# A change to a kernel

A Trainium2 kernel in Tile. Each change is traced through the code before it is run; then its result is given, and at the end why.

## The inputs

From the reference program:

~~~python
D_MODEL = 1024
BATCH = 1
SEQ = 512
DEPTH = 1
CHUNK = 64
N_MEM = 256
HEAD_DIM = 64
D_MIX = D_MODEL
FOX_HEADS = D_MIX // 2 // HEAD_DIM
CHK_HEADS = D_MIX // 2 // HEAD_DIM
D_FOX = FOX_HEADS * HEAD_DIM
D_CHK = CHK_HEADS * HEAD_DIM
LEFT_CHUNKS = 8
BAND = (LEFT_CHUNKS + 1) * CHUNK
MAX_REL = 128
N_REL = 2 * MAX_REL + 1
Q_BLOCK = 128
MEM_HEADS = 4
MEM_HEAD_DIM = D_MODEL // MEM_HEADS
D_FF = 4 * D_MODEL
EPS = 1e-6
D_IN = 3 * D_FOX + FOX_HEADS + 3 * D_CHK
D_MIX_2 = D_MODEL
ATT_HEADS = 8
ATT_KV_HEADS = 2
ATT_HEAD_DIM = 64
WINDOW = 128
ATT_BLOCK = 128
GLA_HEADS = 4
GLA_DK = 64
GLA_DV = 128
GLA_GATE_RANK = 16
GLA_TAU = 16.0
GLA_CHUNK = 64
PEER_HEADS = 8
PEER_QDIM = 256
N_KEYS = 128
N_EXPERTS = N_KEYS * N_KEYS
PEER_TOPK = 16
PEER_BLOCK = 128
NORM_EPS = 1e-6
ATT_Q_W = ATT_HEADS * ATT_HEAD_DIM
ATT_KV_W = ATT_KV_HEADS * ATT_HEAD_DIM
GLA_QK_W = GLA_HEADS * GLA_DK
GLA_V_W = GLA_HEADS * GLA_DV
IN_WIDTH = sum(IN_SIZES)
_drawn_inputs = setup_inputs
def setup_inputs(seed=0):
    out = dict(first_inputs(seed))
    for name, value in second_inputs(seed + 1).items():
        if name != "x":
            out[name + "_2"] = value
    return out
def setup_inputs(seed=0):
    import zlib
    import numpy as np
    out = dict(_drawn_inputs(seed))
    spreads = {}
    factors = {'b_ada_2': 6.126,
     'norm1_w_2': 8.0,
     'attn_sinks_2': 8.0,
     'gla_gate_bias_2': 8.0,
     'gla_norm_w_2': 8.0,
     'norm2_w_2': 8.0,
     'peer_wq_2': 7.655,
     'peer_subkeys_2': 7.643,
     'peer_u_2': 8.0,
     'peer_v_2': 7.606,
     'final_norm_w_2': 2.736}
    for name, (base, spread) in spreads.items():
        noise = np.random.default_rng([zlib.crc32(name.encode()), seed]).standard_normal(out[name].shape)
        drawn = base * np.exp(spread * noise) if base else spread * noise
        out[name] = __import__('jax').numpy.asarray(drawn.astype(out[name].dtype))
    for name, factor in factors.items():
        out[name] = (out[name] * factor).astype(out[name].dtype)
    return out
~~~

## The kernel

This version passes the check below. Parts that the changes do not touch are left out, as marked.

~~~python
from contextlib import ExitStack
import numpy as np
import concourse.bass as bass
import concourse.tile as tile
from concourse import mybir
from concourse.masks import make_identity
F32 = mybir.dt.float32
F32R = mybir.dt.float32r
BF = mybir.dt.bfloat16
I32 = mybir.dt.int32
U32 = mybir.dt.uint32
AF = mybir.ActivationFunctionType
OP = mybir.AluOpType
AX = mybir.AxisListType
PSUM = bass.MemoryType.PSUM
S = 512
D = 1024
NT = S // 128
BIG = 1e30
EPS = 1e-6
class Cols:
    def __init__(self, pool, nt, tag="hT"):
        self.hi = pool.tile([128, nt, 8, 128], F32R, name=tag + "hi")
        self.lo = pool.tile([128, nt, 8, 128], F32R, name=tag + "lo")
    def tile(self, t, k):
        return tuple(x[:, t, k, :] for x in (self.hi, self.lo))
    def span(self, t0, t1, k):
        return tuple(x[:, t0:t1, k, :] for x in (self.hi, self.lo))
class Net:
    def __init__(self, tc, a, out):
        self.tc, self.nc, self.a, self.out = tc, tc.nc, a, out
    BANKS = {"mm": 3, "lg": 2, "pt": 2, "pv": 1}
    def bank(self, tag="mm"):
        return self.psum.tile([128, 512], F32, name=tag, bufs=self.BANKS[tag])
    def pools(self, c, wide, raw, hl, side=None):
        P = lambda name, bufs: c.enter_context(self.tc.tile_pool(reuse_waits="tile", name=name, bufs=bufs, side=side))
        return wide, P("wraw", raw), P("whl", hl)
    def weights(self, src, sub=None):
# ... lines 39 to 41 left out
        raw = raw_p.tile([128, wide], F32, name="wraw")[:, :r * c]
        self.load = nc.sync.dma_start(raw, src.rearrange("p a b -> p (a b)"))
        hi = hl_p.tile([128, wide], F32R, name="whi")[:, :r * c]
        lo = hl_p.tile([128, wide], F32R, name="wlo")[:, :r * c]
# ... lines 46 to 50 left out
    def mm3(self, ps, w, x, start, stop):
        mm = self.nc.tensor.matmul
        mm(ps, w[0], x[0], start=start, stop=False)
        mm(ps, w[0], x[1], start=False, stop=False)
        mm(ps, w[1], x[0], start=False, stop=stop)
    def rsq(self, ms):
        nc = self.nc
        v = self.small.tile([128, 1], F32, name="rv")
        nc.gpsimd.tensor_scalar(v, ms[:, 0:1], EPS, ms[:, 1:2], op0=OP.add, op1=OP.add)
        y = self.small.tile([128, 1], F32, name="ry")
        nc.gpsimd.tensor_tensor(y, v, self.mhalf, op=OP.pow)
        return y
    def bcast_row(self, pool, src, n, name, eng=None, **kw):
        t = pool.tile([128, n], F32, name=name, **kw)
        (eng or self.nc.gpsimd).dma_start(t, bass.AP(tensor=src.tensor, offset=src.offset, ap=[[0, 128], [1, n]]))
        return t
    def square(self, x, ms):
        junk = self.small.tile([128, 512], BF, name="junk", bufs=2)
        self.nc.scalar.activation(junk, x, AF.Square, scale=D ** -0.5, accum_out=ms)
    def norm(self, xt, g, shift=None, out=None, then=None):
        nc = self.nc
        ms = self.small.tile([128, 2], F32, name="ms")
# ... lines 73 to 75 left out
        h = self.row.tile([128, D], F32, name="rowt") if out is None else out
# ... lines 77 to 84 left out
    def to_T(self, h, hT, t):
        nc = self.nc
        for half in range(2):
            pt = self.bank("pt").rearrange("p (a b) -> p a b", a=4)
            for i in range(4):
                d = half * 4 + i
                nc.tensor.transpose(pt[:, i, :], h[:, d * 128:(d + 1) * 128], self.ident)
            k = slice(half * 4, half * 4 + 4)
            nc.scalar.activation(hT.hi[:, t, k, :], pt, AF.Copy)
            nc.vector.tensor_sub(hT.lo[:, t, k, :], pt, hT.hi[:, t, k, :].bitcast(F32))
    def row_hl(self, hT, i, u):
        u = u.rearrange("p (t n) -> p t n", n=128)
        self.nc.scalar.activation(hT.hi[:, :, i, :], u, AF.Copy)
        self.nc.vector.tensor_sub(hT.lo[:, :, i, :], u, hT.hi[:, :, i, :].bitcast(F32))
    def proj_T(self, ws, x, nt, evacs, tags=("mm", "mm")):
        parts = len(ws)
        banks = [[self.bank(tags[n % len(tags)]) for _ in range(2)] for n in range(parts)]
# ... lines 102 to 112 left out
    def flush(self, keep=0):
        while len(self.put_off) > keep:
            self.put_off.pop(0)()
    def proj_rows(self, ws, x, nt, evac):
        for t in range(nt):
            ps = self.bank()
            for kc, w in enumerate(ws):
                n = w[0].shape[2]
                for kk in range(4):
                    k = kc * 4 + kk
                    self.mm3(ps[:, :n], x.tile(t, k), (w[0][:, kk, :], w[1][:, kk, :]), k == 0, k == 7)
            self.flush(1)
            evac(t, ps[:, :n])
    def post(self, ms, halves, xt):
        nc = self.nc
        r = self.rsq(ms)
        for i in range(2):
            sl = slice(i * 512, (i + 1) * 512)
            nc.vector.scalar_tensor_tensor(xt[:, sl], halves[i], r[:, 0:1], xt[:, sl], op0=OP.mult, op1=OP.add)
    def out_proj(self, src, hT, g, then):
        nc = self.nc
        w0 = [self.weights(src[0, 0]), self.weights(src[0, 1])]
        y0 = self.acc.tile([128, NT, 512], F32, name="y0")
        ms = self.small.tile([128, NT, 2], F32, name="msy", bufs=1)
        def first(t, ps):
            self.square(ps, ms[:, t, 0:1])
            nc.vector.tensor_mul(y0[:, t, :], ps, g[:, 0:512])
        self.proj_rows(w0, hT, NT, first)
        w1 = [self.weights(src[1, 0]), self.weights(src[1, 1])]
        def second(t, ps):
            self.square(ps, ms[:, t, 1:2])
            y = self.row.tile([128, D], F32, name="rowt")[:, 0:512]
            nc.vector.tensor_mul(y, ps, g[:, 512:])
            self.post(ms[:, t, :], (y0[:, t, :], y), self.x[:, t, :])
            then(t)
        self.proj_rows(w1, hT, NT, second)
    def softmax(self, p, w, negmax):
        nc = self.nc
        s = self.small.tile([128, 1], F32, name="sum")
        nc.scalar.activation(p, p, AF.Exp, bias=negmax, scale=-1.0, accum_out=s)
        r = self.small.tile([128, 1], F32, name="rsum")
        nc.vector.reciprocal(r, s)
        nc.vector.tensor_scalar(p, p, r[:, 0:1], None, op0=OP.mult)
    def p_T(self, ps, nb, pp):
        nc = self.nc
        pT = pp.tile([128, 8, 128], F32, name="pT", bufs=2)
        blocks = [p[:, n * 128:(n + 1) * 128] for p in ps for n in range(nb)]
        per = 4 if nb in (1, 2, 4) else 3
        for b0 in range(0, 2 * nb, per):
            group = blocks[b0:b0 + per]
            pt = self.bank("pt").rearrange("p (a b) -> p a b", a=4)
            for n, x in enumerate(group):
                nc.tensor.transpose(pt[:, n, :], x, self.ident)
            nc.scalar.activation(pT[:, b0:b0 + len(group), :], pt[:, 0:len(group), :], AF.Copy)
        return pT[:, 0:2 * nb, :].rearrange("p (j n) t -> p j n t", j=2)
    def attention_pair(self, q, k, v, i, addends, ps, pp):
        nc = self.nc
        rows = [slice(64 * j, 64 * j + 64) for j in range(2)]
        for t in range(NT):
# ... lines 172 to 176 left out
            for j in range(2):
                p = pp.tile([128, S], F32, name="p")
                nm = self.small.tile([128, 1], F32, name="nm")
# ... lines 180 to 188 left out
    def add_square(self, y, sqs, n, pool):
        sq = pool.tile([128, S], F32, name="ysq", bufs=3)
        self.nc.scalar.activation(sq, y, AF.Square)
        if n in (0, 3):
            sqs.append(sq)
        else:
            self.nc.gpsimd.tensor_add(sqs[0], sqs[0], sq)
    def norm_yT(self, ys, sqs, g):
        nc = self.nc
        ms = self.bank("lg")
        for n, sq in enumerate(sqs):
            nc.tensor.matmul(ms, self.ones, sq, start=n == 0, stop=n == 1)
        r = self.neg_rsq(ms, 1.0 / 512)
        for n, y in enumerate(ys):
            nc.vector.scalar_tensor_tensor(y, y, g[:, n:n + 1], r, op0=OP.mult, op1=OP.mult)
    def mixer(self, hT):
        nc, a = self.nc, self.a
        with ExitStack() as c:
            big = c.enter_context(self.tc.tile_pool(reuse_waits="tile", name="mixbig", bufs=1))
            qkp = c.enter_context(self.tc.tile_pool(reuse_waits="tile", name="mixqk", bufs=4))
            pp = c.enter_context(self.tc.tile_pool(reuse_waits="tile", name="mixp", bufs=6))
            qk = {}
            v = {}
            def evac(name, ch):
                def f(m, ps):
                    n = name if name[1] == "q" else "k"
                    t = qk[name, ch * 2 + m] = qkp.tile([128, S], F32, name=n, bufs=5 if n == "k" else 4)
                    nc.scalar.activation(t, ps, AF.Copy, scale=-0.125 if name[1] == "q" else 1.0)
                return f
            def q_k(name, ch):
                w = self.weights(a["w_in_qk"][["fq", "fk", "cq", "ck"].index(name) * 2 + ch])
                self.proj_T([w], hT, NT, [evac(name, ch)])
            def val(name, i):
                v[name] = big.tile([128, NT, 512], F32, name=name)
                ws = [self.weights(a["w_in_v"][i, 0]), self.weights(a["w_in_v"][i, 1])]
                self.proj_rows(ws, hT, NT, lambda t, ps: nc.scalar.activation(v[name][:, t, :], ps, AF.Copy))
# ... lines 225 to 228 left out
            ct = big.tile([128, NT, 8], F32, name="ct")
            cs = big.tile([8, S], F32, name="cs")
# ... lines 231 to 234 left out
            gy = big.tile([128, 32], F32, name="gy")[:, 0:8]
# ... lines 236 to 238 left out
            def fox(i):
                def addend(h):
                    cb = self.bcast_row(pp, cs_d[h:h + 1, :], S, "hb", bufs=4)
                    def f(t, w):
                        b = pp.tile([128, S], F32, name="cbias", bufs=4)
                        nc.vector.tensor_scalar(b[:, :w], cb[:, :w], ct[:, t, h:h + 1], None, op0=OP.add)
                        nc.gpsimd.affine_select(out=b[:, w - 128:w], in_=b[:, w - 128:w], pattern=[[-1, 128]],
                                                compare_op=OP.is_ge, fill=BIG, base=0, channel_multiplier=1)
                        return b[:, :w]
                    return f
# ... lines 249 to 253 left out
            def chk(i):
                def addend(h):
                    b = pp.tile([128, S], F32, name="hb", bufs=4)
                    nc.gpsimd.dma_start(b, a["rel"][h])
                    nc.vector.tensor_scalar(b, b, -1.0, None, op0=OP.mult)
                    nc.gpsimd.memset(b[0:64, 448:512], BIG)
                    return lambda t, w: b[:, S - w:]
                ps = self.bank("pv")
                self.attention_pair(qk["cq", i], qk["ck", i], v["cv"], i, [addend(2 * i + j) for j in range(2)],
                                    ps, pp)
                nc.vector.tensor_copy(qk["cq", i], ps)
                self.add_square(qk["cq", i], sqs, i, pp)
# ... lines 266 to 284 left out
    def forget(self, hT, cs, ct):
        nc, a = self.nc, self.a
        pool = self.row
        tile8 = lambda n, dt=F32: pool.tile([128, 8, 128], dt, name="rowt")
        wfr = self.small.tile([128, 8, 8], F32, name="wfr", bufs=1)
# ... lines 290 to 296 left out
        ps = self.bank()
        for k in range(8):
            self.mm3(ps.rearrange("p (t n) -> p t n", n=128), (wf[0][:, k, :], wf[1][:, k, :]), hT.span(0, NT, k), k == 0, k == 7)
        bf = self.small.tile([8, 1], F32, name="bf", bufs=1)
        nc.gpsimd.dma_start(bf, a["b_fgt"].rearrange("o h -> h o"))
        zz = pool.tile([8, 2, S], F32, name="rowt")
# ... lines 303 to 305 left out
        one = self.small.tile([8, 1], F32, name="one8", bufs=1)
        nc.vector.memset(one, 1.0)
        nc.vector.tensor_tensor_scan(cs, one.to_broadcast([8, S]), z, 0.0, op0=OP.mult, op1=OP.add)
# ... lines 309 to 312 left out
    def logsig(self, e, z):
        nc = self.nc
        nc.scalar.activation(e, z, AF.Abs)
        nc.scalar.activation(e, e, AF.Exp, scale=-1.0)
        nc.vector.tensor_scalar(e, e, 1.0, None, op0=OP.add)
        nc.scalar.activation(e, e, AF.Ln)
        nc.vector.scalar_tensor_tensor(z, z, 0.0, e, op0=OP.min, op1=OP.subtract)
    def mem_kv(self, mk_d, mv_d, between):
        nc, a = self.nc, self.a
        g = self.bcast_row(self.gain, a["g_mem_kv"], D, "gain", nc.sync)
        with ExitStack() as c:
            mp = c.enter_context(self.tc.tile_pool(reuse_waits="tile", name="memT", bufs=1))
            mT = Cols(mp, 2, tag="mT")
            for t in range(2):
                m = self.row.tile([128, D], F32, name="rowt")
                nc.sync.dma_start(m, a["mem"][0, t * 128:(t + 1) * 128, :])
                self.to_T(self.norm(m, g, None, m), mT, t)
            mk = mp.tile([128, 8, 256], F32, name="mk")
            mv = mp.tile([128, 2, D], F32, name="mv")
            def evac(ch):
                return lambda m, ps: nc.scalar.activation(mk[:, ch * 2 + m, :], ps, AF.Copy)
# ... lines 334 to 342 left out
    def mem_attention(self, hT, mk, mv):
        nc, a = self.nc, self.a
        with ExitStack() as c:
            big = c.enter_context(self.tc.tile_pool(reuse_waits="tile", name="memq", bufs=1))
            pp = c.enter_context(self.tc.tile_pool(reuse_waits="tile", name="memp", bufs=6))
            ptp = c.enter_context(self.tc.tile_pool(reuse_waits="tile", name="mempt", bufs=2))
            mq = big.tile([128, 8, S], F32, name="mq")
            def evac(ch):
                return lambda m, ps: nc.scalar.activation(mq[:, ch * 2 + m, :], ps, AF.Copy, scale=-1.0 / 16)
# ... lines 352 to 355 left out
            for h in range(4):
                pT = ptp.tile([128, 2, S], F32, name="mpT")
                for t in range(NT):
# ... lines 359 to 362 left out
                    nm = self.small.tile([128, 1], F32, name="nm")
                    nc.vector.tensor_reduce(nm, lg[:, 0:256], axis=AX.X, op=OP.min)
                    p = pp.tile([128, 256], F32, name="mp")
                    s = self.small.tile([128, 1], F32, name="sum")
                    nc.scalar.activation(p, lg[:, 0:256], AF.Exp, bias=nm[:, 0:1], scale=-1.0, accum_out=s)
                    r = self.small.tile([128, 1], F32, name="rsum")
# ... lines 369 to 381 left out
    def feed_forward(self, hT, g, side, then):
        nc, a = self.nc, self.a
        with ExitStack() as c:
            rp = c.enter_context(self.tc.tile_pool(reuse_waits="tile", name="ffr", bufs=2))
            tp = c.enter_context(self.tc.tile_pool(reuse_waits="tile", name="fft", bufs=3))
            ap = c.enter_context(self.tc.tile_pool(reuse_waits="tile", name="ffacc", bufs=1))
            y = ap.tile([128, NT, D], F32, name="ffy")
            ms = self.small.tile([128, NT, 2], F32, name="msy", bufs=1)
            for gr in range(8):
                r = (rp.tile([128, 4, S], F32R, name="rhi"), rp.tile([128, 4, S], F32R, name="rlo"))
                def evac(ch):
                    def f(m, ps):
                        u = tp.tile([128, S], F32, name="ffu")
                        nc.scalar.activation(u, ps, AF.Relu)
                        nc.scalar.activation(u, u, AF.Square)
                        nc.scalar.activation(r[0][:, ch * 2 + m, :], u, AF.Copy)
                        nc.vector.tensor_sub(r[1][:, ch * 2 + m, :], u, r[0][:, ch * 2 + m, :].bitcast(F32))
                    return f
# ... lines 400 to 432 left out
    def modulation(self, mod, pool):
        nc, a = self.nc, self.a
        cs = pool.tile([128, 16], F32, name="cs")[:, 0:8]
        nc.gpsimd.dma_start(cs, a["c_2"].rearrange("o (k p) -> p (o k)", p=128))
        e = pool.tile([128, 16], F32, name="silu")[:, 0:8]
        nc.scalar.activation(e, cs, AF.Exp, scale=-1.0)
        nc.vector.tensor_scalar(e, e, 1.0, None, op0=OP.add)
        nc.vector.reciprocal(e, e)
        nc.vector.tensor_mul(cs, cs, e)
        for n in range(6):
            acc = pool.tile([128, D], F32, name="macc")
            for q in range(4):
                w = pool.tile([128, 2048], F32, name="wada")
                nc.sync.dma_start(w, a["w_ada_2"][n, q])
                for kk in range(2):
                    k = 2 * q + kk
                    wk = w[:, kk * D:(kk + 1) * D]
                    if k == 0:
                        nc.vector.tensor_scalar(acc, wk, cs[:, 0:1], None, op0=OP.mult)
                    else:
                        nc.vector.scalar_tensor_tensor(acc, wk, cs[:, k:k + 1], acc, op0=OP.mult, op1=OP.add)
                if q < 3:
                    yield
            hi = self.row.tile([128, D], F32R, name="rowt")
            nc.scalar.activation(hi, acc, AF.Copy)
            lo = self.row.tile([128, D], F32R, name="rowt")
            nc.gpsimd.tensor_sub(lo, acc, hi.bitcast(F32))
            b = self.row.tile([1, D], F32, name="rowt")
            nc.gpsimd.dma_start(b, a["b_ada_2"][:, n * D:(n + 1) * D])
            for half in range(2):
                sl = slice(half * 512, (half + 1) * 512)
                ps = self.bank("pv")
                nc.tensor.matmul(ps, self.ones_r, hi[:, sl], start=True, stop=False)
                nc.tensor.matmul(ps, self.ones_r, lo[:, sl], start=False, stop=True)
                nc.vector.tensor_add(b[:, sl], ps[0:1, :], b[:, sl])
            nc.gpsimd.dma_start(mod[n:n + 1, :], b)
            yield
    def mod_row(self, mod, n, pool=None):
        return self.bcast_row(pool or self.gain, mod[n:n + 1, :], D, "gain")
    def gla(self, qT, kT, b, v, gnw, outs, big, pp):
        nc = self.nc
        for i in range(2):
            att = pp.tile([128, 2, NT, 128], F32, name="att", bufs=1)
            bi = b[:, i, :]
            for lev in range(-1, 7):
                if lev < 0:
                    ql, kl = qT[i], kT[i]
                else:
                    m = 1 << lev
                    e = pp.tile([128, S], F32, name="ge")
                    bv = bi.rearrange("p (n w) -> p n w", w=2 * m)
                    ev = e.rearrange("p (n w) -> p n w", w=2 * m)
                    nc.gpsimd.tensor_sub(ev, bv, bv[:, :, m - 1:m].to_broadcast([128, S // (2 * m), 2 * m]))
                    nc.scalar.activation(e, e, AF.Abs)
                    nc.scalar.activation(e, e, AF.Exp, scale=-1.0)
                    ql = pp.tile([128, S], F32, name="gql")
                    nc.vector.tensor_mul(ql, qT[i], e)
                    kl = pp.tile([128, S], F32, name="gkl")
                    nc.gpsimd.tensor_mul(kl, kT[i], e)
                pss = [self.bank("mm").rearrange("p (a b) -> p a b", a=NT) for _ in range(2)]
                for t in range(NT):
                    c = slice(t * 128, (t + 1) * 128)
                    for j in range(2):
                        r = slice(64 * j, 64 * j + 64)
                        nc.tensor.matmul(pss[j][:, t, :], kl[r, c], ql[r, c], start=True, stop=True)
                for j, ps in enumerate(pss):
                    if lev < 0:
                        nc.vector.tensor_mul(att[:, j], ps, self.ident[:, None, :].to_broadcast([128, NT, 128]))
                    else:
                        nc.vector.copy_predicated(
                            att[:, j], self.levmask[:, lev:lev + 1, :].to_broadcast([128, NT, 128]), ps)
                yield
            qb = pp.tile([128, S], F32, name="gql")
            nc.scalar.activation(qb, bi, AF.Exp)
            last = bi.rearrange("p (t w) -> p t w", w=128)[:, :, 127:128]
            dec = self.small.tile([128, NT], F32, name="dec", bufs=2)
            nc.scalar.activation(dec[:, :, None], last, AF.Exp)
            nc.vector.tensor_mul(qb, qb, qT[i])
            kd = pp.tile([128, S], F32, name="gkl")
            nc.vector.tensor_sub(kd.rearrange("p (t w) -> p t w", w=128), last.to_broadcast([128, NT, 128]),
                                 bi.rearrange("p (t w) -> p t w", w=128))
            nc.scalar.activation(kd, kd, AF.Exp)
            nc.gpsimd.tensor_mul(kd, kd, kT[i])
            states = pp.tile([128, NT, 128], F32, name="gst", bufs=1)
            kdT = pp.tile([128, NT - 1, 128], F32, name="ge")
            pt = self.bank("pt").rearrange("p (a b) -> p a b", a=4)
            for t in range(NT - 1):
                nc.tensor.transpose(pt[:, t, :], kd[:, t * 128:(t + 1) * 128], self.ident)
            nc.scalar.activation(kdT, pt[:, 0:NT - 1, :], AF.Copy)
            for t in range(NT - 1):
                ps = self.bank("pt")
                nc.tensor.matmul(ps[:, 0:256], kdT[:, t, :], v[:, t, 128 + i * 256:128 + (i + 1) * 256],
                                 start=True, stop=True)
                for j in range(2):
                    r = slice(64 * j, 64 * j + 64)
                    src = ps[r, j * 128:(j + 1) * 128]
                    if t == 0:
                        nc.vector.tensor_copy(states[r, 1, :], src)
                    else:
                        nc.vector.scalar_tensor_tensor(states[r, t + 1, :], states[r, t, :], dec[r, t:t + 1], src,
                                                       op0=OP.mult, op1=OP.add)
            for j in range(2):
                h = 2 * i + j
                r = slice(64 * j, 64 * j + 64)
                ps = self.bank("pv")
                for t in range(NT):
                    c = slice(t * 128, (t + 1) * 128)
                    if t:
                        nc.tensor.matmul(ps[:, c], states[r, t, :], qb[r, c], start=True, stop=False)
                    nc.tensor.matmul(ps[:, c], v[:, t, 128 + h * 128:128 + (h + 1) * 128], att[:, j, t, :],
                                     start=t == 0, stop=True)
                o = big.tile([128, S], F32, name=f"g{'qk'[j]}{i}")
                nc.scalar.activation(o, ps, AF.Copy)
                sq = pp.tile([128, S], F32, name="gkl")
                nc.scalar.activation(sq, o, AF.Square)
                ms = self.bank("lg")
                nc.tensor.matmul(ms, self.ones, sq, start=True, stop=True)
                nc.vector.scalar_tensor_tensor(o, o, gnw[:, 0:1], self.neg_rsq(ms, 1.0 / 128), op0=OP.mult, op1=OP.mult)
                outs.append(o)
                yield
    def silu_times(self, o, g, pp):
        nc = self.nc
        e = pp.tile([128, S], F32, name="ge")
        nc.scalar.activation(e, g, AF.Exp)
        nc.gpsimd.tensor_mul(o, o, g)
        nc.scalar.activation(e, e, AF.Ln, bias=self.one[:, 0:1])
        nc.scalar.activation(e, e, AF.Exp, scale=-1.0)
        nc.vector.tensor_mul(o, o, e)
    def neg_rsq(self, ms, scale):
        nc = self.nc
        vy = self.row.tile([128, 2, S], F32, name="rowt")
        v, y = vy[:, 0, :], vy[:, 1, :]
        nc.scalar.activation(y, ms, AF.Ln, bias=self.eps[:, 0:1], scale=scale)
        nc.scalar.activation(y, y, AF.Exp, scale=-0.5)
        nc.scalar.activation(v, y, AF.Square, scale=(0.5 * scale) ** 0.5)
        nc.vector.scalar_tensor_tensor(v, ms, EPS / scale, v, op0=OP.add, op1=OP.mult)
        nc.vector.scalar_tensor_tensor(y, v, -1.5, y, op0=OP.add, op1=OP.mult)
        return y
    def window(self, heads, qT, kT, v, sink, nsink, pp):
        nc = self.nc
        rows = [slice(64 * j, 64 * j + 64) for j in range(2)]
        for i in heads:
            ps = self.bank("pv")
            for t in range(NT):
                nb = min(t + 1, 2)
                w = nb * 128
                c = slice(t * 128, (t + 1) * 128)
                lgs = [self.bank("lg") for _ in range(2)]
                for j in range(2):
                    nc.tensor.matmul(lgs[j][:, :w], qT[i][rows[j], c], kT[rows[j], (t + 1) * 128 - w:(t + 1) * 128],
                                     start=True, stop=True)
                pt = self.bank("pt").rearrange("p (a b) -> p a b", a=4)
                for j in range(2):
                    h = i + 4 * j
                    p = pp.tile([128, 256], F32, name="wp", bufs=3)
                    mx = self.small.tile([128, 1], F32, name="mx")
                    nc.vector.tensor_tensor_reduce(p[:, :w], lgs[j][:, :w], self.wmask[:, 256 - w:], 1.0, 3e38,
                                                   OP.add, OP.min, mx)
                    nm = self.small.tile([128, 1], F32, name="nm")
                    nc.vector.tensor_scalar(nm, mx, nsink[:, h:h + 1], None, op0=OP.min)
                    s = self.small.tile([128, 1], F32, name="sum")
                    nc.scalar.activation(p[:, :w], p[:, :w], AF.Exp, bias=nm[:, 0:1], scale=-1.0, accum_out=s)
                    es = self.small.tile([128, 1], F32, name="es")
                    nc.scalar.activation(es, sink[:, h:h + 1], AF.Exp, bias=nm[:, 0:1])
                    nc.vector.tensor_add(s, s, es)
                    nc.vector.reciprocal(s, s)
                    nc.vector.tensor_scalar(p[:, :w], p[:, :w], s[:, 0:1], None, op0=OP.mult)
                    for n in range(nb):
                        nc.tensor.transpose(pt[:, j * nb + n, :], p[:, n * 128:(n + 1) * 128], self.ident)
                pT = pp.tile([128, 4, 128], F32, name="wpT")
                nc.scalar.activation(pT[:, 0:2 * nb, :], pt[:, 0:2 * nb, :], AF.Copy)
                for n in range(nb):
                    for j in range(2):
                        nc.tensor.matmul(ps[rows[j], c], v[:, t + 1 - nb + n, j * 64:j * 64 + 64], pT[:, j * nb + n, :],
                                         start=n == 0, stop=n == nb - 1)
                if t == NT - 1:
                    nc.scalar.activation(qT[i], ps, AF.Copy)
                yield
    def mixer2(self, hT):
        nc, a = self.nc, self.a
        with ExitStack() as c:
            big = c.enter_context(self.tc.tile_pool(reuse_waits="tile", name="m2big", bufs=1))
            pp = c.enter_context(self.tc.tile_pool(reuse_waits="tile", name="m2p", bufs=2))
            self.levmask = big.tile([128, 7, 128], U32, name="levmask")
            nc.gpsimd.dma_start(self.levmask, self.levmask_d)
            self.window_mask(big)
            kT = big.tile([128, S], F32, name="akT")
            lru = self.row.tile([16, S + 256], F32, name="rowt")
            lr, up = lru[:, 0:S], lru[:, S:]
            nc.gpsimd.dma_start(up, a["gla_gate_up_2"][0])
            gb = big.tile([128, 2], F32, name="gb")
            nc.gpsimd.dma_start(gb, a["gla_gate_bias_2"].rearrange("o (i p) -> p (o i)", p=128))
            sink = big.tile([128, 24], F32, name="sink")[:, 0:8]
# ... lines 626 to 628 left out
            def keep(names, scale=1.0):
                def evac(m, ps):
                    t = tiles[names[m]] = big.tile([128, S], F32, name=names[m])
                    nc.scalar.activation(t, ps, AF.Copy, scale=scale)
                return evac
            def proj(ch, *args):
                self.proj_T([self.weights(a["w_in_qk_2"][ch])], hT, NT, [keep(*args)])
            def k_lr(m, ps):
                if m == 0:
                    nc.scalar.activation(kT, ps, AF.Copy)
                else:
                    nc.scalar.activation(lr, ps[0:16, :], AF.Copy)
# ... lines 641 to 643 left out
            z = big.tile([128, 2, S], F32, name="b")
            scr = self.row.tile([128, 2, S], F32, name="rowt")
# ... lines 646 to 651 left out
            reset = self.row.tile([128, NT, 128], F32, name="rowt")
# ... lines 653 to 657 left out
            v = big.tile([128, NT, 640], F32, name="v2")
# ... lines 659 to 662 left out
            T = lambda p, n: [tiles[f"{p}{i}"] for i in range(n)]
            nsink = big.tile([128, 24], F32, name="nsink")[:, 0:8]
            nc.vector.tensor_scalar(nsink, sink, -1.0, None, op0=OP.mult)
            gnw = big.tile([128, 1], F32, name="gnw")
# ... lines 667 to 688 left out
    def level_masks(self, out):
        nc = self.nc
        it = self.row.tile([128, 8, 128], I32, name="rowt")
# ... lines 692 to 695 left out
        ft = self.row.tile([128, 8, 128], F32, name="rowt")
# ... lines 697 to 700 left out
        ge = self.row.tile([128, 8, 128], F32, name="rowt")
        for lev in range(8):
            nc.vector.tensor_scalar(ge[:, lev, :], x, float(1 << lev), None, op0=OP.is_ge)
        mask = self.row.tile([128, 8, 128], U32, name="rowt")
        nc.vector.tensor_sub(mask[:, 0:7, :], ge[:, 0:7, :], ge[:, 1:8, :])
        nc.gpsimd.dma_start(out, mask[:, 0:7, :])
    def window_mask(self, pool):
        nc = self.nc
        self.wmask = pool.tile([128, 256], F32, name="wmask")
        nc.gpsimd.memset(self.wmask, 0.0)
        nc.gpsimd.affine_select(out=self.wmask[:, 0:128], in_=self.wmask[:, 0:128], pattern=[[1, 128]],
                                compare_op=OP.is_gt, fill=BIG, base=0, channel_multiplier=-1)
        nc.gpsimd.affine_select(out=self.wmask[:, 128:256], in_=self.wmask[:, 128:256], pattern=[[-1, 128]],
                                compare_op=OP.is_ge, fill=BIG, base=0, channel_multiplier=1)
    def top16(self, x, v, ix, pp, n):
        nc = self.nc
        nc.vector.max(v[:, 0:8], x)
        nc.vector.max_index(ix[:, 0:8], v[:, 0:8], x)
        y = pp.tile([128, n], F32, name=f"rest{n}")
        nc.vector.match_replace(y, v[:, 0:8], x, -3e38)
        nc.vector.max(v[:, 8:16], y)
        nc.vector.max_index(ix[:, 8:16], v[:, 8:16], y)
    def route(self, hT, psum, pk, sel, gates, fill):
        nc, a = self.nc, self.a
        sc0 = pk.tile([128, 16, 128], F32, name="sc0")
        with ExitStack() as c:
            big = c.enter_context(self.tc.tile_pool(reuse_waits="tile", name="rbig", bufs=1))
            pp = c.enter_context(self.tc.tile_pool(reuse_waits="tile", name="rp", bufs=2))
            n = NT - 1
            best = big.tile([128, n, 8, 16], F32, name="best")
            for h in range(8):
                v = pp.tile([128, n, 2, 16], F32, name="tv")
                ix = pp.tile([128, n, 2, 16], U32, name="ix")
                ws = [self.weights(a["peer_wq_2"][2 * h + two], nc.gpsimd) for two in range(2)]
                qs = [psum.tile([128, NT, 128], F32, name="q") for _ in range(2)]
# ... lines 736 to 740 left out
                for two in range(2):
                    m = 2 * h + two
                    skT = pp.tile([128, 128], F32, name="skT", bufs=4)
                    nc.gpsimd.dma_start(skT, a["peer_skT"][m])
                    qT = pp.tile([128, NT, 128], F32, name="qT")
                    nc.scalar.activation(qT, qs[two], AF.Copy)
                    ps = psum.tile([128, NT, 128], F32, name="sc")
                    for t in range(NT):
                        nc.tensor.matmul(ps[:, t, :], qT[:, t, :], skT, start=True, stop=True)
                    sc = pp.tile([128, n, 128], F32, name="sc")
# ... lines 751 to 758 left out
    def top_pairs(self, v, ix, n, best, sel, pp):
        nc = self.nc
        cand = pp.tile([128, n, 112], F32, name="cand")
# ... lines 762 to 765 left out
        pos = pp.tile([128, n, 16], U32, name="pos")
        for t in range(n):
            self.top16(cand[:, t, :], best[:, t, :], pos[:, t, :], pp, 112)
        u = pp.tile([128, 4, n, 16], U32, name="posu")
# ... lines 770 to 773 left out
        f = pp.tile([128, 5, n, 16], F32, name="posf")
        nc.vector.tensor_copy(f[:, 0:4], u)
        nc.vector.tensor_copy(f[:, 4], pos)
        ab = pp.tile([128, 2, n, 16], F32, name="posab")
# ... lines 778 to 780 left out
        ixf = pp.tile([128, n, 2, 16], BF, name="ixf")
        nc.vector.tensor_copy(ixf, ix)
        oh = pp.tile([128, 2, n * 16, 16], BF, name="oh")
# ... lines 784 to 790 left out
    def soften(self, best, gates, n):
        nc = self.nc
        g4 = gates.rearrange("p t (h k) -> p (t h) k", k=16)
        b4 = best.rearrange("p t h k -> p (t h) k")
        nc.vector.tensor_sub(g4, b4, b4[:, :, 0:1].to_broadcast([128, n * 8, 16]))
        nc.scalar.activation(g4, g4, AF.Exp)
        s = self.small.tile([128, n * 8], F32, name=f"gsum{n}", bufs=1)
        nc.vector.reduce_sum(s, g4, axis=AX.X)
        nc.vector.reciprocal(s, s)
        nc.vector.tensor_mul(g4, g4, s[:, :, None].to_broadcast([128, n * 8, 16]))
    def spread(self, sel, gates, psum, g, fill):
        nc = self.nc
        with ExitStack() as c:
            pp = c.enter_context(self.tc.tile_pool(reuse_waits="tile", name="sp", bufs=2))
            for t in range(1, NT):
                pt = psum.tile([128, 4, 128], F32, name="q")
# ... lines 807 to 809 left out
                st = pp.tile([128, 3, 128], F32, name="selT")
                nc.vector.tensor_copy(st, pt[:, 0:3, :])
                for b in range(8):
                    out = pp.tile([128, 128, 16], F32, name="gst")
                    for q in range(4):
                        c0 = b * 16 + q * 4
                        io = self.iotaf[:, None, :].to_broadcast([128, 4, 128])
                        oi = pp.tile([128, 4, 128], F32, name="oi", bufs=4)
# ... lines 818 to 820 left out
                        oj = pp.tile([128, 4, 128], F32, name="oj", bufs=4)
                        nc.vector.tensor_tensor(oj, st[:, 1, c0:c0 + 4, None].to_broadcast([128, 4, 128]), io,
                                                op=OP.is_equal)
                        ps = psum.tile([128, 4, 128], F32, name="g")
# ... lines 825 to 829 left out
    def sparse(self, h2, sc0, sel, gates, pp, rp, y):
        nc, a = self.nc, self.a
        best = rp.tile([128, 1, 8, 16], F32, name="best0", bufs=1)
        ei = []
        def tops():
            for h in range(8):
                v = rp.tile([128, 1, 2, 16], F32, name="tv")
                ix = rp.tile([128, 1, 2, 16], U32, name="ix")
# ... lines 838 to 842 left out
                e = rp.tile([128, 2, 16], F32, name="ef")
# ... lines 844 to 846 left out
                ei.append(rp.tile([128, 2, 16], I32, name="ei", bufs=8))
# ... lines 848 to 850 left out
        hid = rp.tile([128, 128], F32, name="hid", bufs=1)
        def rows_of(n, k):
            r = pp.tile([128, D], F32, name="rows")
            nc.gpsimd.indirect_dma_start(out=r, out_offset=None, in_=a["peer_v_2" if n else "peer_u_2"],
                                         in_offset=bass.IndirectOffsetOnAxis(ap=ei[k // 16][:, n, k % 16:k % 16 + 1],
                                                                             axis=0))
            return r
        for _ in range(6):
# ... lines 859 to 876 left out
    def peer(self, hT, h2d, x4d, mod):
        nc, a, tc = self.nc, self.a, self.tc
        DT = S - 128
        KEPT, EARLY = 8, 40
# ... lines 881 to 883 left out
        with ExitStack() as c:
            P = lambda name, bufs, **kw: c.enter_context(tc.tile_pool(reuse_waits="tile", name=name, bufs=bufs, **kw))
# ... lines 886 to 890 left out
            sel = keep.tile([128, NT, 2, 128], F32, name="sel")
            gates = keep.tile([128, NT, 128], F32, name="gates")
            y = keep.tile([128, D], F32, name="ysparse")
            h2t = keep.tile([128, D], F32, name="h2t")
# ... lines 895 to 899 left out
            def hid(limit=128):
# ... lines 901 to 906 left out
                ps = hid_ps.tile([128, DT], F32, name="hidT")
# ... lines 908 to 911 left out
                t = (kept_p if j < KEPT else away_p if aside else hs_p).tile([128, DT], F32, name="aside" if aside else "hs")
# ... lines 913 to 917 left out
            def early(n):
                for _ in range(n):
                    hid(EARLY)
            with ExitStack() as c2:
                psum = c2.enter_context(tc.tile_pool(reuse_waits="tile", name="rpsum", bufs=2, space=PSUM))
# ... lines 923 to 928 left out
            outs = [[outs_p.tile([128, 512], F32, name=f"o{t}{half}") for half in range(2)] for t in range(NT - 1)]
            c3 = c.enter_context(ExitStack())
            rows_p = c3.enter_context(tc.tile_pool(reuse_waits="tile", name="prows", bufs=5))
            r0 = c3.enter_context(tc.tile_pool(reuse_waits="tile", name="r0", bufs=2))
# ... lines 933 to 935 left out
            def load_g(n, parts):
                if n not in gjs:
                    gjs[n] = ga_p.tile([128, DT // 16, 8, 16], F32, name="gj", bufs=2)
                for q in parts:
                    b = slice(q * part, (q + 1) * part)
                    nc.sync.dma_start(gjs[n][:, b], g[b, :, n * 8:n * 8 + 8, :].rearrange("b i j t -> i b j t"))
            def back(p):
                if p < 128 and KEPT <= order[p] < EARLY:
                    i = order[p]
                    hs[i] = back_p.tile([128, DT], F32, name="back")
                    nc.sync.dma_start(hs[i], away[i - KEPT])
            def out(p):
# ... lines 948 to 957 left out
                ah = ga_p.tile([128, DT], F32R, name="ah")
                nc.scalar.activation(ah, x, AF.Copy)
                al = ga_p.tile([128, DT], F32R, name="al")
# ... lines 961 to 973 left out
            def step():
                nonlocal n_u, done
                n_u += 1
                with tc.issue_after(self.lo.ins):
                    while done < n_u * 7 // 5:
                        next(work, None)
                        done += 1
# ... lines 981 to 995 left out
            for t in range(NT):
                xt = fin.tile([128, D], F32, name="fx")
                nc.gpsimd.dma_start(xt, x4d[t])
                o = fin.tile([128, D], F32, name="fo", bufs=2)
# ... lines 1000 to 1004 left out
    def block2(self, mod, hT):
        nc, a, tc = self.nc, self.a, self.tc
        with ExitStack() as c:
            oT = self.mixer2(hT)
            accp = c.enter_context(tc.tile_pool(reuse_waits="tile", name="acc2", bufs=1))
            g1 = self.mod_row(mod, 2, accp)
            s2 = accp.tile([128, D], F32, name="scale2")
# ... lines 1012 to 1017 left out
            pad = self.ctx.enter_context(tc.tile_pool(reuse_waits="tile", name="pad", bufs=1, side="right"))
            pad.tile([128, 24], F32, name="pad")
# ... lines 1020 to 1023 left out
            def half(n):
                sl = slice(n * 512, (n + 1) * 512)
                def f(t, ps):
                    y = self.row.tile([128, D], F32, name="rowt")[:, 0:512]
                    nc.vector.tensor_mul(y, ps, g1[:, sl])
                    (nc.vector if n else nc.gpsimd).tensor_add(self.x[:, t, sl], self.x[:, t, sl], y)
                    if n:
                        fin(t)
                return f
            def fin(t):
                h = self.norm(self.x[:, t, :], s2, sh)
                self.put_off.append(lambda: self.to_T(h, hT, t))
                if t == 0:
                    nc.gpsimd.dma_start(h2d, h)
                nc.gpsimd.dma_start(x4d[t], self.x[:, t, :])
# ... lines 1039 to 1043 left out
    def build(self, ctx):
        tc, nc, a = self.tc, self.nc, self.a
        self.ctx, self.put_off = ctx, []
        P = lambda name, bufs, **kw: ctx.enter_context(tc.tile_pool(reuse_waits="tile", name=name, bufs=bufs, **kw))
        self.const = P("const", 1)
        self.small = P("small", 4)
        self.hT = Cols(P("hT", 1), NT)
        with ExitStack() as c:
            args = self.before_peer(c)
        self.peer(*args)
    def before_peer(self, ctx):
        tc, nc, a = self.tc, self.nc, self.a
        P = lambda name, bufs, **kw: ctx.enter_context(tc.tile_pool(reuse_waits="tile", name=name, bufs=bufs, **kw))
        self.psum = P("psum", 8, space=PSUM)
        self.row = P("row", 3)
# ... lines 1059 to 1061 left out
        self.ident = const.tile([128, 128], F32, name="ident")
        make_identity(nc, self.ident)
        ones = self.row.tile([128, 128], F32, name="rowt")
        nc.gpsimd.memset(ones, 1.0)
        self.ones_r = const.tile([128, 128], F32R, name="ones")
# ... lines 1067 to 1069 left out
        self.one = const.tile([128, 1], F32, name="one")
        nc.vector.memset(self.one, 1.0)
        self.eps = const.tile([128, 1], F32, name="eps")
        nc.vector.memset(self.eps, EPS)
        self.mhalf = const.tile([128, 1], F32, name="mhalf")
        nc.vector.memset(self.mhalf, -0.5)
        const.tile([128, 8], F32, name="pad")
        ii = self.row.tile([128, 128], I32, name="rowt")
        nc.gpsimd.iota(ii, pattern=[[1, 128]], base=0, channel_multiplier=0)
        self.iotaf = const.tile([128, 128], F32, name="iotaf")
        const.tile([128, 24], F32, name="pad2")
        nc.vector.tensor_copy(self.iotaf, ii)
        def gain(name):
            return self.bcast_row(self.gain, a[name], D, "gain")
        def normed(gname, hT):
            g = gain(gname)
            def then(t):
                h = self.norm(self.x[:, t, :], g)
                self.put_off.append(lambda: self.to_T(h, hT, t))
            return then
# ... lines 1090 to 1092 left out
        with tc.tile_pool(reuse_waits="tile", name="xin", bufs=4) as xin:
            def first():
                g = gain("g_mix_pre")
                for t in range(NT):
                    xt = xin.tile([128, D], F32, name="xin")
                    nc.sync.dma_start(xt, a["x"][0, t * 128:(t + 1) * 128, :])
                    self.to_T(self.norm(xt, g, None, xt), hT, t)
            self.mem_kv(mk_d, mv_d, first)
        yT = self.mixer(hT)
        self.x = P("x", 1).tile([128, NT, D], F32, name="x")
        nc.gpsimd.dma_start(self.x, a["x"][0].rearrange("(t p) d -> p t d", p=128))
        with ExitStack() as c1:
            keep = c1.enter_context(tc.tile_pool(reuse_waits="tile", name="b1keep", bufs=1))
            self.acc = c1.enter_context(tc.tile_pool(reuse_waits="tile", name="acc", bufs=1))
            mk = keep.tile([128, 8, 256], F32, name="mk")
            nc.gpsimd.dma_start(mk, mk_d)
            mv = keep.tile([128, 2, D], F32, name="mv")
# ... lines 1110 to 1116 left out
        with ExitStack() as c1:
            mp = c1.enter_context(tc.tile_pool(reuse_waits="tile", name="mod1", bufs=1))
            mod = tc.dram_tile([6, D], F32, name="mod")
            self.levmask_d = tc.dram_tile([128, 7, 128], U32, name="levmask_d")
            s1 = mp.tile([128, D], F32, name="scale1")
            sh = []
            def then(t):
                if t == 0:
                    n1 = self.row.tile([128, D], F32, name="rowt")
                    w = a["norm1_w_2"]
                    nc.gpsimd.dma_start(n1, bass.AP(tensor=w.tensor, offset=w.offset, ap=[[0, 128], [1, D]]))
                    nc.vector.scalar_tensor_tensor(s1, self.mod_row(mod, 1), 1.0, n1, op0=OP.add, op1=OP.mult)
                    sh.append(self.mod_row(mod, 0))
                h = self.norm(self.x[:, t, :], s1, sh[0])
                self.put_off.append(lambda: self.to_T(h, hT2, t))
            self.feed_forward(hT, gain("g_ff_post"), self.modulation(mod, mp), then)
        return (*self.block2(mod, hT2), mod)
def stat(w):
    n = w.shape[1]
    return np.ascontiguousarray(w.reshape(8, 128, n // 256, 256).transpose(2, 1, 0, 3))
def rows(w):
    n = w.shape[1]
    return np.ascontiguousarray(w.reshape(2, 4, 128, n // 512, 512).transpose(3, 0, 2, 1, 4))
# ... lines 1140 to 1183 left out
def kernel(**inputs):
# ... lines 1185 to 1188 left out
    a = {n: nc.dram_tensor(n, v.shape, mybir.dt.from_np(v.dtype), kind="ExternalInput").ap()
         for n, v in arrays.items()}
    out = nc.dram_tensor("out", (1, S, D), F32, kind="ExternalOutput").ap()
# ... lines 1192 to 1197 left out
~~~

## The check

Each version is built for the chip and then run in the instruction-level simulator with its race detector on. The run must end, and the outputs must be finite and agree with the reference within bounds. A version can fail by a data race, a semaphore race, a deadlock, NaN or inf, wrong values, a read of memory that it has not written, or a refusal by the build. The simulator fills memory that was never written with NaN and refuses most reads of bytes that still belong to an earlier tile. Tile gives a tile its slot at its first write; tiles of one tag take their slots in the order in which the code first writes them, while other ready work may be reordered; a deadlock over slots is found when the kernel is built.

## Change 1, to the kernel above

~~~diff
--- before.py
+++ after.py
@@ -474,47 +474,54 @@
         for i in range(2):
             att = pp.tile([128, 2, NT, 128], F32, name="att", bufs=1)
             bi = b[:, i, :]
-            for lev in range(-1, 7):
-                if lev < 0:
-                    ql, kl = qT[i], kT[i]
-                else:
-                    m = 1 << lev
-                    e = pp.tile([128, S], F32, name="ge")
-                    bv = bi.rearrange("p (n w) -> p n w", w=2 * m)
-                    ev = e.rearrange("p (n w) -> p n w", w=2 * m)
-                    nc.gpsimd.tensor_sub(ev, bv, bv[:, :, m - 1:m].to_broadcast([128, S // (2 * m), 2 * m]))
-                    nc.scalar.activation(e, e, AF.Abs)
-                    nc.scalar.activation(e, e, AF.Exp, scale=-1.0)
-                    ql = pp.tile([128, S], F32, name="gql")
-                    nc.vector.tensor_mul(ql, qT[i], e)
-                    kl = pp.tile([128, S], F32, name="gkl")
-                    nc.gpsimd.tensor_mul(kl, kT[i], e)
-                pss = [self.bank("mm").rearrange("p (a b) -> p a b", a=NT) for _ in range(2)]
+            ps = [self.bank("mm").rearrange("p (a b) -> p a b", a=NT) for _ in range(2)]
+            for t in range(NT):
+                c = slice(t * 128, (t + 1) * 128)
+                for j in range(2):
+                    r = slice(64 * j, 64 * j + 64)
+                    nc.tensor.matmul(ps[j][:, t, :], kT[i][r, c], qT[i][r, c], start=True, stop=True)
+            for j in range(2):
+                nc.vector.tensor_mul(att[:, j], ps[j], self.ident[:, None, :].to_broadcast([128, NT, 128]))
+            yield
+            for lev in range(7):
+                m = 1 << lev
+                n = S // (2 * m)
+                halves = lambda x: [x.rearrange("p (n h w) -> p n h w", h=2, w=m)[:, :, h, :] for h in range(2)]
+                e = pp.tile([128, S], F32, name="ge", bufs=3)
+                w = pp.tile([128, S], F32, name="gw", bufs=3)
+                (b0, b1), (e0, e1), (w0, w1) = halves(bi), halves(e), halves(w)
+                mid = b0[:, :, m - 1:m].to_broadcast([128, n, m])
+                nc.gpsimd.tensor_sub(e0, mid, b0)
+                nc.vector.tensor_sub(e1, b1, mid)
+                nc.scalar.activation(e, e, AF.Exp)
+                nc.vector.tensor_mul(w0, halves(kT[i])[0], e0)
+                nc.vector.tensor_mul(w1, halves(qT[i])[1], e1)
+                pss = [self.bank("mm")[:, 0:256].rearrange("p (a b) -> p a b", a=NT) for _ in range(2)]
                 for t in range(NT):
                     c = slice(t * 128, (t + 1) * 128)
                     for j in range(2):
                         r = slice(64 * j, 64 * j + 64)
-                        nc.tensor.matmul(pss[j][:, t, :], kl[r, c], ql[r, c], start=True, stop=True)
-                for j, ps in enumerate(pss):
-                    if lev < 0:
-                        nc.vector.tensor_mul(att[:, j], ps, self.ident[:, None, :].to_broadcast([128, NT, 128]))
-                    else:
-                        nc.vector.copy_predicated(
-                            att[:, j], self.levmask[:, lev:lev + 1, :].to_broadcast([128, NT, 128]), ps)
+                        nc.tensor.matmul(pss[j][:, t, :].rearrange("p (n w) -> p n w", w=m), w[r, c],
+                                         halves(w[r, c])[1], start=True, stop=True)
+                mask = halves(self.levmask[:, lev, :])[1][:, None].to_broadcast([128, NT, 64 // m, m])
+                for j in range(2):
+                    nc.vector.copy_predicated(
+                        att[:, j].rearrange("p t (n h w) -> p t n h w", h=2, w=m)[:, :, :, 1, :], mask,
+                        pss[j].rearrange("p t (n w) -> p t n w", w=m))
                 yield
-            qb = pp.tile([128, S], F32, name="gql")
+            qb = pp.tile([128, S], F32, name="gw", bufs=3)
             nc.scalar.activation(qb, bi, AF.Exp)
             last = bi.rearrange("p (t w) -> p t w", w=128)[:, :, 127:128]
             dec = self.small.tile([128, NT], F32, name="dec", bufs=2)
             nc.scalar.activation(dec[:, :, None], last, AF.Exp)
             nc.vector.tensor_mul(qb, qb, qT[i])
-            kd = pp.tile([128, S], F32, name="gkl")
+            kd = pp.tile([128, S], F32, name="gw", bufs=3)
             nc.vector.tensor_sub(kd.rearrange("p (t w) -> p t w", w=128), last.to_broadcast([128, NT, 128]),
                                  bi.rearrange("p (t w) -> p t w", w=128))
             nc.scalar.activation(kd, kd, AF.Exp)
             nc.gpsimd.tensor_mul(kd, kd, kT[i])
             states = pp.tile([128, NT, 128], F32, name="gst", bufs=1)
-            kdT = pp.tile([128, NT - 1, 128], F32, name="ge")
+            kdT = pp.tile([128, NT - 1, 128], F32, name="ge", bufs=3)
             pt = self.bank("pt").rearrange("p (a b) -> p a b", a=4)
             for t in range(NT - 1):
                 nc.tensor.transpose(pt[:, t, :], kd[:, t * 128:(t + 1) * 128], self.ident)
@@ -543,7 +550,7 @@
                                      start=t == 0, stop=True)
                 o = big.tile([128, S], F32, name=f"g{'qk'[j]}{i}")
                 nc.scalar.activation(o, ps, AF.Copy)
-                sq = pp.tile([128, S], F32, name="gkl")
+                sq = pp.tile([128, S], F32, name="gw", bufs=3)
                 nc.scalar.activation(sq, o, AF.Square)
                 ms = self.bank("lg")
                 nc.tensor.matmul(ms, self.ones, sq, start=True, stop=True)
@@ -552,7 +559,7 @@
                 yield
     def silu_times(self, o, g, pp):
         nc = self.nc
-        e = pp.tile([128, S], F32, name="ge")
+        e = pp.tile([128, S], F32, name="ge", bufs=3)
         nc.scalar.activation(e, g, AF.Exp)
         nc.gpsimd.tensor_mul(o, o, g)
         nc.scalar.activation(e, e, AF.Ln, bias=self.one[:, 0:1])
~~~

### Trace

1. The diff, hunk by hunk.
- Hunk 1a: the `lev < 0` trip becomes its own block: two "mm" banks, 8 matmuls, 2 `tensor_mul` into `att`, one `yield`.
- Hunk 1b: for levels 0..6, `e` (tag "ge", bufs 2 to 3) and one new tile `w` (tag "gw", bufs 3) replace `ql` ("gql") and `kl` ("gkl"). `Abs` is gone. The matmul writes 64 columns per `t` into `bank[:, 0:256]`. `copy_predicated` writes second-half columns of `att`.
- Hunk 1c: `qb` and `kd` move to "gw"; `kdT` takes bufs 3.
- Hunk 2: `sq` moves to "gw".
- Hunk 3: `e` in `silu_times` takes bufs 3.

2. Diagonal block. Operands are those of the old `lev < 0` trip. Row groups 0:64 and 64:128 write separate banks `ps[0]`, `ps[1]`. `tensor_mul` writes all of `att[:, j]`, zero off the diagonal. Each `i` still yields 1 + 7 + 2 = 10 times, as 8 + 2 before. The name `ps` is rebound in the later loops before use.

3. Are `e` and `w` fully written? `e0` (GpSimd) and `e1` (VectorE) cover the two halves of every 2m block. At m=1, n=256, `e0` is the even columns and `e1` the odd ones. At m=64, n=4, `e0` is columns 0:64 of each 128. `Exp` then reads all 512 columns. `w0` and `w1` cover `w` in the same way before the matmul reads `w[r, c]`. The GpSimd `tensor_sub` has SBUF operands only. All two-input VectorE instructions start at partition 0.

4. Can `Exp` overflow without `Abs`? The old code took exp(-|b - mid|). The lines forming `b` are left out (mixer2). The printed code uses `Exp(bi)` and `Exp(last - bi)` as decay factors, and `reset` has shape [128, NT, 128], so `b` falls within each 128-column tile. Since 2m ≤ 128, no block crosses a tile. In the first half, position s ≤ mid gives mid - b0 ≤ 0. In the second half, b1 - mid ≤ 0. Both exponents equal -|b - mid|, so `e` ≤ 1 and the values match the old ones.

5. Product layout. `att` rows are keys s (stationary columns) and its columns are queries t. The lines forming the mask's `x` are left out. The printed `ge[lev] - ge[lev+1]` selects 2^lev ≤ x < 2^(lev+1). A causal pair at level lev has s in the first half and t in the second half of one 2m block. For such a pair, stationary column s of `w` is k·e0 and moving column t is q·e1, the old product. Rows s in second halves hold q·q terms that are finite and not causal pairs of this level. At m=1, t=0: moving columns 1, 3, ..., 127 go to PSUM columns 0..63. At m=8, t=2: 8 runs of 8 go to columns 128..191. At m=64, t=3: tile columns 64..127 go to PSUM columns 192..255. The copy reads columns 0..255, all written. Each matmul has `start=True, stop=True`. The Trainium skill, "PSUM — Partial Sum Buffer", states that such a matmul clears bits over the bank, not data, so earlier `t` blocks survive.

6. Mask view. `levmask[:, lev, :]` is [128, 128]; `halves(...)[1]` is [128, 64/m, m]; broadcasting gives [128, 4, 64/m, m]. The `att` view and the `pss[j]` view have this shape too. In elements, the mask steps are (0, 2m, 1), the output steps are (128, 2m, 1), and the PSUM steps are (64, m, 1). Column n·2m + m + w of `att` meets the same mask column and PSUM column t·64 + n·m + w. The indices agree.

7. Is the copy's operand form legal? The old call had two free dims per operand: mask (0, 1) over [4, 128]. The new call has three. For the output, t steps 128 = (64/m)·2m, so t and n can merge. The PSUM side is contiguous. The mask does not merge for middle levels: at m=2 it is [[0, 4], [4, 32], [1, 2]], three real free dims. At m=1 and m=64 a unit dim drops out. The Trainium skill, "DVE: scalar operands, raw-bit mode, write accounting and state across instructions", names a layout `s3s3d3_tt` with three 3-D patterns. A two-source instruction in that layout fits three free dims. Which layout `copy_predicated` uses, the Trainium skill does not say, so nothing printed shows a refusal, and the question stays open. One input alone is in PSUM, the mask is U32 as before, and the only SBUF input starts at partition 0.

8. Matmul operands. The moving pattern [64, 64/m, m] has steps (2m, 1), free dims only, and starts at partition 0 or 64 like the stationary `w[r, c]` [64, 128]. The output [128, 64/m, m] is 64 fp32 columns, inside one bank. Both operands read the same tile, which is two reads.

9. Slots of "gw", three of them. For one `i` the first writes go `w`(0..6), `qb`, `kd`, `sq`(j=0), `sq`(j=1): numbers 0..10. `qb` (7) needs `w`(4) released, and `kd` (8) needs `w`(5); both are released by their matmuls. `sq`(0), number 9, finds `qb` live, while `w`(6) and `kd` are released by matmuls and transposes that do not depend on `sq`. `sq`(1), number 10: if slots rotate, it takes the slot of `qb`. The last readers of `qb` are the j=1 matmuls `matmul(ps[:, c], states[r, t, :], qb[r, c], ...)`. `sq`(1) already depends on them through `o`, and they need only the "pv" bank, which `activation(o, ps, AF.Copy)` of j=0 frees. No cycle forms. For i=1, `w`(0) waits on tiles of i=0 whose readers precede it in the code.

10. Slots of "ge". Each `e` is released by the `w0` and `w1` multiplies. `kdT` is released by three matmuls. All three printed uses (`e`, `kdT`, `silu_times`) carry bufs=3. The old `window` and `silu_times` callers lie in left-out lines of mixer2, and any further use of these tags there cannot be seen.

11. Space. Each tile is 2 KiB per partition. Before: "ge" 2, "gql" 2, "gkl" 2 slots, 12 KiB. After: "ge" 3, "gw" 3, also 12 KiB. PSUM is unchanged: two "mm" banks of three per level, each released by its copy.

12. Neighbours and removed waits. VectorE now runs `tensor_sub(e1)`, `tensor_mul(w0)`, `tensor_mul(w1)` and two copies per level. `Exp` waits on both subtractions, the multiplies wait on `Exp`, and the matmuls wait on both multiplies, all through tile dependencies that Tile tracks. The removed `Abs` and the GpSimd multiply carried only edges on `e` and `kl`, and those are replaced by the edges above. The copies into `att` follow the diagonal write on the same tile.

13. Weighing. Values, coverage, slots and space close. No fault is certain. The one open point is a build refusal of the three-dim `copy_predicated` mask at levels 1..5, which no printed line proves. The riskiest data access is the matmul's read of all of `w[r, c]`, closed by `tensor_mul(w0, ...)` and `tensor_mul(w1, ...)` together writing every column. The forecast is a pass, with a build refusal the likeliest alternative.

Verdict before the run: it passes the check (chance of passing: 66 in 100).

### Result

The version passed the check. It also gave the right result on a Trainium2 chip.

## Why change 1 passed

A near version failed with a data race:

~~~text
PsumBankConflict: PSUM bank conflict (core 0): PE WRITE(mm_7725) and the earlier PE WRITE(mm_7725) both use PSUM bank 4, partitions 0-31, and nothing orders them: the earlier instruction is PE instruction #4423 and engine PE is only synchronized with PE instructions through #4412. PSUM collision: two Tensor Engine matmuls from different row tiles (stationary operands at SBUF partitions 0 and 64, tiling mode 64x128) write the same PSUM bank quadrant (partitions 0-127 and 0-127) without ordering. The PE array runs different row tiles of one tiling mode concurrently; on trn2 this is NRT error 1004 (PSUM_COLLISION) at 4 or more fp32 columns per matmul and silently wrong sums at 1-2 columns.
[cut]
~~~

From that version to this one:

~~~diff
--- before.py
+++ after.py
@@ -497,16 +497,16 @@
                 nc.vector.tensor_mul(w0, halves(kT[i])[0], e0)
                 nc.vector.tensor_mul(w1, halves(qT[i])[1], e1)
-                ps = self.bank("mm").rearrange("p (j a b) -> p j a b", j=2, a=NT)
+                pss = [self.bank("mm")[:, 0:256].rearrange("p (a b) -> p a b", a=NT) for _ in range(2)]
                 for t in range(NT):
                     c = slice(t * 128, (t + 1) * 128)
                     for j in range(2):
                         r = slice(64 * j, 64 * j + 64)
-                        nc.tensor.matmul(ps[:, j, t, :].rearrange("p (n w) -> p n w", w=m), w[r, c],
+                        nc.tensor.matmul(pss[j][:, t, :].rearrange("p (n w) -> p n w", w=m), w[r, c],
                                          halves(w[r, c])[1], start=True, stop=True)
-                mask = halves(self.levmask[:, lev, :])[1][:, None]
-                nc.vector.copy_predicated(
-                    att.rearrange("p j t (n h w) -> p (j t) n h w", h=2, w=m)[:, :, :, 1, :],
-                    mask.to_broadcast([128, 2 * NT, 64 // m, m]),
-                    ps.rearrange("p j t (n w) -> p (j t) n w", w=m))
+                mask = halves(self.levmask[:, lev, :])[1][:, None].to_broadcast([128, NT, 64 // m, m])
+                for j in range(2):
+                    nc.vector.copy_predicated(
+                        att[:, j].rearrange("p t (n h w) -> p t n h w", h=2, w=m)[:, :, :, 1, :], mask,
+                        pss[j].rearrange("p t (n w) -> p t n w", w=m))
                 yield
             qb = pp.tile([128, S], F32, name="gw", bufs=3)
~~~

The halved products need 64 columns per matmul, so 2 heads × 4 tiles × 64 = 512 fp32 columns fit exactly one bank. That invites packing both heads together, and the near version did so: `ps = self.bank("mm").rearrange("p (j a b) -> p j a b", j=2, a=NT)`.

The inner `for j` loop alternates stationary operands `w[r, c]` starting at partitions 0 and 64, each 64×128. Both write partitions 0-127. The message describes this shape: "stationary operands at SBUF partitions 0 and 64, tiling mode 64x128", PSUM bank 4. It names one "mm" tile, `mm_7725`, for both writes. The level matmuls are the only matmuls that differ between the two versions, so the pair is a j=0 and a j=1 matmul of this loop.

The deciding rule is in the message and in the Trainium skill, "PSUM — Partial Sum Buffer": different row tiles may not write one bank × quadrant at once, and software must keep them apart. Program order on TensorE does not, because row tiles run concurrently. At 64 columns the skill's measurement gives error 1004; no chip run of the near version is shown.

The passing version holds through `pss = [self.bank("mm")[:, 0:256]... for _ in range(2)]`. `bank()` allocates [128, 512] fp32, a full 2 KiB bank, and the slice only narrows the view. Each row tile therefore has its own bank. The diagonal block does the same with `ps[j]`.

The trace in hindsight. Steps 3-6 and 9 carried the forecast, but the main risk was only half closed. Step 2 noted separate banks for the diagonal block; step 8 never asked this of the level matmuls, and step 13 ranked another access riskiest.

Step 3, "All two-input VectorE instructions start at partition 0": this holds for the new level instructions, but the unchanged `scalar_tensor_tensor(states[r, t + 1, :], ...)` starts at partition 64 for j=1. Step 11, "Each tile is 2 KiB": `kdT` is 3 × 128 × 4 = 1536 bytes; the 12 KiB slot totals stand. Step 12, "carried only edges on `e` and `kl`": the GpSimd multiply also read `kT[i]`, now read by `tensor_mul(w0, ...)`.

Step 7's doubt is settled: the three-dim `copy_predicated` mask built and ran correctly on the chip. Steps 4, 5 and 10 rested on left-out lines (`b`, the mask's `x`, callers in `mixer2`).

To carry over. When a change shrinks matmul outputs so that several fit one PSUM bank, check the start partition of each stationary operand: matmuls from different row tiles of one tiling mode that write the same partitions need separate banks, or a wait or an explicit drain between them, even at disjoint columns.
